# A change to a kernel

A Trainium2 kernel in Tile. Each change is traced through the code before it is run; then its result is given, and at the end why.

## The inputs

From the reference program:

~~~python
D_MODEL = 2048
BATCH = 1
SEQ = 512
DEPTH = 1
D_MIX = D_MODEL
GLA_WIDTH = D_MIX // 2
MLSTM_WIDTH = D_MIX - GLA_WIDTH
GLA_HEADS = 4
MLSTM_HEADS = 4
GLA_DV = GLA_WIDTH // GLA_HEADS
GLA_DK = GLA_DV // 2
MLSTM_DV = MLSTM_WIDTH // MLSTM_HEADS
MLSTM_DQK = MLSTM_DV // 2
GLA_QK = GLA_HEADS * GLA_DK
MLSTM_QK = MLSTM_HEADS * MLSTM_DQK
GLA_LOWRANK = 16
GLA_TAU = 16.0
CONV_WIDTH = 4
CHUNK = 64
D_FF = 4 * D_MODEL
ALPHA = (2.0 * DEPTH) ** 0.25
BETA = (8.0 * DEPTH) ** -0.25
LN_EPS = 1e-5
N_MOD = 6
SPLITS = (GLA_QK, GLA_QK, GLA_WIDTH, GLA_WIDTH, GLA_LOWRANK,
          MLSTM_QK, MLSTM_QK, MLSTM_WIDTH, MLSTM_WIDTH, MLSTM_HEADS, MLSTM_HEADS)
D_IN = sum(SPLITS)
kernel_name = "hybrid_gla_mlstm_deepnorm_adaln"
_first_inputs = setup_inputs
_narrow_inputs = setup_inputs
~~~

The reference program's inputs, by name, type and shape:

~~~text
x: float32 [1, 512, 2048]
c: float32 [1, 2048]
w_ada: float32 [1, 2048, 12288]
b_ada: float32 [1, 12288]
w_in: float32 [1, 2048, 6168]
gla_w_alpha_up: float32 [1, 16, 512]
gla_b_alpha: float32 [1, 512]
gla_norm_g: float32 [1, 1024]
mlstm_conv_w: float32 [1, 4, 1024]
mlstm_conv_b: float32 [1, 1024]
mlstm_b_i: float32 [1, 4]
mlstm_b_f: float32 [1, 4]
mlstm_norm_g: float32 [1, 1024]
w_out: float32 [1, 2048, 2048]
ln1_g: float32 [1, 2048]
ln1_b: float32 [1, 2048]
w_ff1: float32 [1, 2048, 8192]
w_ff2: float32 [1, 8192, 2048]
ln2_g: float32 [1, 2048]
ln2_b: float32 [1, 2048]
~~~

## The kernel

This version passes the check below. Parts that the changes do not touch are left out, as marked.

~~~python
import numpy as np
from contextlib import ExitStack
import concourse.bass as bass
import concourse.tile as tile
from concourse import mybir
from concourse.masks import make_identity
from concourse._compat import with_exitstack
F32 = mybir.dt.float32
F32R = mybir.dt.float32r
I32 = mybir.dt.int32
AF = mybir.ActivationFunctionType
ALU = mybir.AluOpType
PSUM = bass.MemoryType.PSUM
P = 128
S = 512
NT = S // P
D = 2048
KT = D // P
DFF = 4 * D
NH = 4
DV = 256
CB = 512
NCB = D // CB
ALPHA = 2.0 ** 0.25
EPS = 1e-5
SH1, SC1, G1, SH2, SC2, G2 = range(6)
TB, RING = 6, 4
KBLOCKS = (1, 2, 3, 4, 4, 2)
XBLOCKS = 3
KX = sum(KBLOCKS[:XBLOCKS])
GBLOCK = 2
R_GLA = (2.5, 5.0, 4.0, 4.0)
R_BG = (0.5, 1.0, 1.0, 1.7, 1.7, 1.7, 1.7)
R_CONV, R_JOBS, R_ML = 1.2, 2.0, 3.5
R_NORM = (8.0, 3.0)
Y_NORM = (4, 2)
EARLY_SUMS = 2
EXTRA = {mybir.EngineType.SP}
TAU = 16.0
ON_A = ((1, 3), (1, 3), (1, 2, 3), (1, 3))
ON_V = ((3, 3),)
QSCALE = 128.0 ** -0.5
GQ, GK, GV, GR, GA = 0, 512, 1024, 2048, 3072
MQ, MK, MV, MO, MI = 3088, 3600, 4112, 5136, 6160
MANUAL = {mybir.EngineType.DVE, mybir.EngineType.Activation}
# ... lines 46 to 50 left out
):
    nc = tc.nc
    V, A, T, G = nc.vector, nc.scalar, nc.tensor, nc.gpsimd
    const = ctx.enter_context(tc.tile_pool(name="const", bufs=1))
    uy = ctx.enter_context(tc.tile_pool(name="uy", bufs=KT))
    strm = ctx.enter_context(tc.tile_pool(name="strm", bufs=3))
    hdram = ctx.enter_context(tc.tile_pool(name="hdram", bufs=1, space=bass.MemoryType.DRAM))
    side = tc.alloc_tile_pool(name="side", bufs=1, side="right")
    psum = ctx.enter_context(tc.tile_pool(name="psum", bufs=1, space=PSUM))
    turns = {"mm": ["mm"]}
    def mm_bank(name, shape=(P, CB)):
        turns["mm"].append(turns["mm"].pop(0))
        kind = turns["mm"][-1]
        return psum.tile(list(shape), F32, tag=kind, bufs=6 if kind == "mm" else 2, name=name)
    def aux_bank(name):
        return psum.tile([P, CB], F32, tag="aux", bufs=2, name=name)
    ident = const.tile([P, P], F32, name="ident")
    make_identity(nc, ident)
    ones = const.tile([P, P], F32, name="ones")
    G.memset(ones, 1.0)
    neghalf = const.tile([P, 16], F32, name="neghalf")
    G.memset(neghalf, -0.5)
    csb = side.tile([P, D], F32, name="csb")
    DH = D // 2
# ... lines 75 to 78 left out
    def load_cols(name, parts):
        n = sum(r for _, r in parts)
        rt = side.tile([n, P], F32, tag="rawb", bufs=RING, name=name + "_r")
        at = 0
        for ap, r in parts:
            nc.sync.dma_start(rt[at:at + r, :], ap)
            at += r
        tp = aux_bank(name + "_p")
        T.transpose(tp[:, :n], rt, ident[:n, :n])
        ct = const.tile([P, n], F32, name=name + "_c")
        V.tensor_copy(ct, tp[:, :n])
        return ct
    def rows(ap):
        return ap.rearrange("o (j p) -> (o j) p", p=P)
# ... lines 93 to 95 left out
    mod = const.tile([P, 96], F32, name="mod")
    msum = const.tile([P, 2, 96], F32, name="msum")
    def split(hi, lo, src, eng=None):
        A.copy(hi, src)
        (eng or V).tensor_tensor(lo, src, hi, ALU.subtract)
    def raw_unit(src, r0, c0, n, name, nt=2):
        raw = strm.tile([P, 2, CB], F32, tag="raw", bufs=3, name=name)
        nc.sync.dma_start(raw[:, :nt, :n],
                          src[r0:r0 + nt * P, c0:c0 + n].rearrange("(t p) c -> p t c", p=P))
        return raw
    def w_unit(src, r0, c0, n, name, eng=None, nt=2):
        raw = raw_unit(src, r0, c0, n, name + "r", nt)
        hi = strm.tile([P, 2, CB], F32R, tag="hi", name=name + "h")
        lo = strm.tile([P, 2, CB], F32R, tag="lo", name=name + "l")
        A.copy(hi[:, :nt, :n], raw[:, :nt, :n])
        pend.append(lambda: (eng or V).tensor_tensor(lo[:, :nt, :n], raw[:, :nt, :n],
                                                     hi[:, :nt, :n], ALU.subtract))
        if eng:
            settle()
        return hi, lo
    pend = []
    def settle():
        while pend:
            pend.pop(0)()
    def ring_b(name):
        return side.tile([P, DH], F32, tag="rawb", bufs=RING, name=name)
    def ada_load(v, k, h):
        raw, r0 = ring_b(f"wr{v}_{k}_{h}"), (v * KT + k) * P
        nc.sync.dma_start(raw, w_ada[r0:r0 + P, h * DH:(h + 1) * DH])
        return raw
    def ada_sum(raw, v, k, h):
        V.scalar_tensor_tensor(raw, raw, 1.0, csb[:, h * DH:(h + 1) * DH], ALU.mult, ALU.mult,
                               accum_out=msum[:, h, v * KT + k:v * KT + k + 1])
    def mod_cols(vs, k0, n):
        m, h0, h1, c_ = (t.rearrange("p (v k) -> p v k", k=KT)[:, vs, k0:k0 + n]
                         for t in (mod, msum[:, 0], msum[:, 1], cA))
        V.tensor_tensor(m, h0, h1, ALU.add)
        V.tensor_tensor(m, m, c_, ALU.add)
    def modc(v, k):
        return mod[:, v * KT + k:v * KT + k + 1]
    def to_row(v, name):
        tp = aux_bank(name + "p")
        T.transpose(tp[:KT, :P], mod[:, v * KT:(v + 1) * KT], ident)
        r = side.tile([KT, P], F32, name=name + "r")
        A.copy(r, tp[:KT, :P])
        d = hdram.tile([KT, P], F32, name=name)
        nc.sync.dma_start(d, r)
        return d.rearrange("(o j) p -> o (j p)", o=1)
    rowd = {}
    def background():
# ... lines 146 to 148 left out
        for i, (v, k, h) in enumerate(todo):
            ada_sum(raws.pop(0), v, k, h)
            if i + RING - 1 < len(todo):
                raws.append(ada_load(*todo[i + RING - 1]))
            if (k, h) == (KT - 1, 1):
# ... lines 154 to 156 left out
                if v == SH2:
                    flags.add("mods")
            while later and later[0][0] <= i:
                later.pop(0)[1]()
            yield
        while later:
            later.pop(0)[1]()
            yield
    bg = background()
    u_hi, u_lo = [None] * KT, [None] * KT
    def uy_tiles(k, name):
        h = uy.tile([P, S], F32R, tag="h", name=f"{name}h{k}")
        l = uy.tile([P, S], F32R, tag="l", name=f"{name}l{k}")
        return h, l
    def mm_T(bank, whi, wlo, t, j, k, act, last, first=0):
        uh, ul = act[0][k], act[1][k]
        sl = slice(j * P, (j + 1) * P)
        T.matmul(bank, lhsT=whi[:, t, sl], rhs=uh, start=k == first, stop=False)
        T.matmul(bank, lhsT=whi[:, t, sl], rhs=ul, start=False, stop=False)
        T.matmul(bank, lhsT=wlo[:, t, sl], rhs=uh, start=False, stop=k == last)
    def mm_N(bank, whi, wlo, t, tt, k, act, last, first=0):
        uh, ul = act[0][k], act[1][k]
        sl = slice(tt * P, (tt + 1) * P)
        T.matmul(bank, lhsT=uh[:, sl], rhs=whi[:, t, :], start=k == first, stop=False)
        T.matmul(bank, lhsT=uh[:, sl], rhs=wlo[:, t, :], start=False, stop=False)
        T.matmul(bank, lhsT=ul[:, sl], rhs=whi[:, t, :], start=False, stop=k == last)
    seq, ready = [], []
    def issue():
        if seq:
            ready.append(seq.pop(0)())
    def take():
        settle()
        issue()
        return ready.pop(0)
    def plan(src, c0, name, k0=0):
        for kp in range(k0 // 2, KT // 2):
            seq.append(lambda kp=kp: w_unit(src, kp * 2 * P, c0, CB, f"{name}w{kp}"))
    streams, credit, waits, flags = {}, {}, [], set()
    def advance(share):
        settle()
        for w in [w for w in waits if w[0] in flags]:
            waits.remove(w)
            w[1]()
        for name, (gen, rate) in list(streams.items()):
            credit[name] = credit.get(name, 0.0) + rate * share
            while credit[name] >= 1.0:
                credit[name] -= 1.0
                next(gen, None)
    def stream(name, gen, rate):
        streams[name] = (gen, rate)
    def rate(name, r):
        streams[name] = (streams[name][0], r)
    def finish(name):
        for _ in streams.pop(name)[0]:
            pass
    jobs0 = []
    def job_stream():
        while True:
            if jobs0:
                jobs0.pop(0)()
            yield
    def flush_jobs():
        while jobs0:
            jobs0.pop(0)()
    def group(mm, name, act, step=None, js=range(4), k0=0):
        banks = {j: mm_bank(f"{name}b{j}") for j in js}
        for kp in range(k0 // 2, KT // 2):
            hi, lo = take()
            for j in js:
                for t in range(2):
                    mm(banks[j], hi, lo, t, j, 2 * kp + t, act, KT - 1, first=k0)
                advance(0.25)
            if step:
                step(kp)
        return banks
    ypool = tc.alloc_tile_pool(name="ypool", bufs=NT)
    mix = tc.alloc_tile_pool(name="mix", bufs=1)
    def tt2k(name, shape=(P, S)):
        return mix.tile(list(shape), F32, tag="t", bufs=TB, name=name)
    def evac_qk(bank, name, scale=None, pad=0):
        o = mix.tile([P, 516], F32, tag="qk", bufs=8, name=name)
        if pad:
            G.memset(o[:, 0:pad], 0.0)
        if scale is None:
            A.copy(o[:, pad:pad + S], bank)
        else:
            A.activation(o[:, pad:pad + S], bank, AF.Copy, scale=scale)
        return o
    def v_tiles(name):
        vt = [mix.tile([P, NH, 258], F32, tag="v", bufs=NT, name=f"{name}{t}") for t in range(NT)]
        for t in vt:
            G.memset(t[:, :, 256:258], 1.0)
        return vt
    def heads(bank):
        return bank.rearrange("p (h d) -> p h d", d=DV)
    gqk = [[], []]
# ... lines 253 to 256 left out
    y = [ypool.tile([P, D], F32, tag="y", name=f"y{t}") for t in range(NT)]
    def x_T(k, bank):
        xb, i = xbs[k]
        tp = bank(f"up{k}")
        for t in range(NT):
            T.transpose(tp[:, t * P:(t + 1) * P], xb[:, t, i * P:(i + 1) * P], ident)
        return tp
    def u_tile(k, tp=None):
        tp = tp or x_T(k, aux_bank)
        uf = tt2k(f"uf{k}")
        A.activation(uf, tp, AF.Identity, bias=modc(SH1, k), scale=modc(SC1, k))
        u_hi[k], u_lo[k] = uy_tiles(k, "u")
        split(u_hi[k], u_lo[k], uf)
    def ada_start(k0, nk):
        xb = y[1 + len(xbn) % 3].rearrange("p (t c) -> p t c", c=CB)
        nc.sync.dma_start(xb[:, :, :nk * P], xr[:, :, k0 * P:(k0 + nk) * P])
        xbn.append(k0)
        xbs.update((k0 + i, (xb, i)) for i in range(nk))
        todo = [(v, k, h) for k in range(k0, k0 + nk) for v in (SC1, SH1) for h in range(2)]
        raws = [ada_load(*u) for u in todo[:RING - 1]]
        yield
        for i, u in enumerate(todo):
            ada_sum(raws.pop(0), *u)
            if i + RING - 1 < len(todo):
                raws.append(ada_load(*todo[i + RING - 1]))
            yield
        mod_cols(slice(SH1, SC1 + 1), k0, nk)
    wg = mix.tile([P, S], F32, tag="row", bufs=3, name="wg")
    wgr = wg[:, :KT * 24].rearrange("p (k c) -> p k c", c=24)
    gate_w = [mix.tile([P, 8, 48], F32R, tag="row", bufs=3, name=f"gw{i}") for i in range(2)]
    def load_gates():
        with nc.allow_non_contiguous_dma(reason="narrow gate columns"):
            for o, c0, n in ((0, GA, 16), (16, MI, 8)):
                nc.sync.dma_start(wgr[:, :, o:o + n],
                                  w_in[:, c0:c0 + n].rearrange("(k p) c -> p k c", p=P))
    def split_gates():
        for i, w in enumerate(gate_w):
            split(w[:, :, 0:24], w[:, :, 24:48], wgr[:, 8 * i:8 * i + 8])
    def gate_mm(k):
        w = gate_w[k // 8][:, k % 8]
        if k:
            T.matmul(gbank[:24], lhsT=w[:, 0:24], rhs=u_lo[k], start=False, stop=False)
        T.matmul(gbank[:48], lhsT=w, rhs=u_hi[k], start=k == 0, stop=k == KT - 1)
        if not k:
            T.matmul(gbank[:24], lhsT=w[:, 0:24], rhs=u_lo[k], start=False, stop=False)
# ... lines 302 to 305 left out
    gss = mix.tile([P, NH, NT], F32, name="gss")
    grs = mix.tile([P, NH, NT], F32, name="grs")
    acol = mix.tile([P, NT, NH], F32, name="acol")
    ecol = mix.tile([P, NT, NH], F32, name="ecol")
    bif = mix.tile([NH, 2], F32, name="bif")
    gq, gk = gqk
    mlg, cc, sTb = {}, {}, []
    maskbig = const.tile([P, P], F32, name="maskbig")
# ... lines 314 to 316 left out
    keep = const.tile([P, P], I32, name="keep")
    keepf = tt2k("keepf", (P, P))
    G.affine_select(out=keepf, in_=ones, pattern=[[1, P]], compare_op=ALU.is_ge,
                    fill=0.0, base=0, channel_multiplier=-1)
    G.tensor_copy(keep, keepf)
    for i in range(2):
        sTb.append(const.tile([P, P], F32, name=f"sT{i}"))
        G.memset(sTb[i], 0.0)
    def partial(j):
        return y[j][:, CB:2 * CB]
    def front():
        for j in range(1, NT):
            A.copy(partial(j), y[0][:, (1, 0, 2, 3)[j] * CB:][:, :CB])
        with nc.allow_non_contiguous_dma(reason="eight values"):
            nc.sync.dma_start(bif[:, 0:1], b_i.rearrange("o h -> h o"))
            nc.sync.dma_start(bif[:, 1:2], b_f.rearrange("o h -> h o"))
        stream("gla", gla(), R_GLA[0])
    def y_room(i):
        return y[i // 2][:, 1024 + i % 2 * S:1024 + (i % 2 + 1) * S]
    def logs():
        gsum = mix.tile([P, S], F32, tag="row", bufs=3, name="gall")
        A.copy(gsum[:48], gbank[:48])
        glow = y_room(7)[:24]
        nc.sync.dma_start(glow, gsum[24:48])
        wal = ring_b("wal")[:16, :S]
        nc.sync.dma_start(wal, w_alpha)
        zg, zw = (mix.tile([80, S], F32R, tag="row", bufs=3, name=n) for n in ("zg", "zw"))
        G.memset(zg.bitcast(F32), 0.0)
        G.memset(zw.bitcast(F32), 0.0)
        for r in (0, 32):
            A.copy(zw[r:r + 16], wal)
        V.tensor_tensor(zw[64:80], wal, zw[0:16], ALU.subtract)
        cc["C"] = load_cols("cC", [(rows(b_alpha), 4), (rows(gla_g), 8)])
        yield
        V.tensor_tensor(gsum[:24], gsum[:24], glow, ALU.add)
        mi, mf = (tt2k(n, (NH, S)) for n in ("mi", "mf"))
        nc.sync.dma_start(mi, gsum[16:20])
        nc.sync.dma_start(mf, gsum[20:24])
        for r in (0, 64):
            A.copy(zg[r:r + 16], gsum[:16])
        V.tensor_tensor(zg[32:48], gsum[:16], zg[0:16], ALU.subtract)
        yield
        es = [tt2k(f"ge{h}") for h in range(NH)]
        zs = [y_room(h) for h in range(NH)]
        for h in range(NH):
# ... lines 362 to 371 left out
        for _, e in pairs:
            A.activation(e, e, AF.Exp, scale=-1.0)
        yield
        for _, e in pairs:
# ... lines 376 to 382 left out
    def ml_gates():
        mi, lf, gc = cc["mi"], cc["mf"], tt2k("gc", (NH, S))
        for n in range(NT):
            sl = slice(n * P, n * P + P)
            V.tensor_tensor_scan(gc[:, sl], ones[:NH], lf[:, sl], 0.0, ALU.mult, ALU.add)
        V.tensor_tensor(mi, mi, gc, ALU.subtract)
        yield
        mrow, wrow = (tt2k(n, (NH, S)) for n in ("mrow", "wrow"))
        mprev = mix.tile([NH, NT], F32, name="mprev")
        V.memset(mprev[:, 0:1], 0.0)
# ... lines 393 to 404 left out
        A.activation(gc, gc, AF.Exp, scale=-1.0)
        yield
        tps = []
        for src, nm in ((mi, "a"), (gc, "e")):
            tps.append(aux_bank("tp" + nm))
            for n in range(NT):
                T.transpose(tps[-1][:, n * NH:(n + 1) * NH], src[:, n * P:n * P + P],
                            ident[:NH, :NH])
        for tp, dst in zip(tps, (acol, ecol)):
            V.tensor_copy(dst, tp[:, :NT * NH].rearrange("p (n h) -> p n h", h=NH))
        both = [mix.tile([36, S], F32R, tag="row", bufs=3, name=n) for n in ("mhl", "whl")]
        for o, r in zip(both, (mrow, wrow)):
            G.memset(o.bitcast(F32), 0.0)
            A.copy(o[0:NH], r)
        yield
        for o, r in zip(both, (mrow, wrow)):
            V.tensor_tensor(o[32:36], r, o[0:NH], ALU.subtract)
        self_ = tt2k("self", (36, S)).rearrange("p (h c) -> p h c", h=NH)
        G.memset(self_, 0.0)
        for r in (0, 32):
# ... lines 425 to 427 left out
        sel = mix.tile([36, NH, P], F32R, tag="row", bufs=3, name="sel")
        A.copy(sel, self_)
        mrow, wrow = both
        mlg.update(mrow=mrow, wrow=wrow, sel=sel)
        yield
    def gla_prep(h, ops):
# ... lines 434 to 440 left out
        ends = mix.tile([P, 2, NT], F32, tag="ends", bufs=2, name=f"ends{h}")
# ... lines 442 to 447 left out
        k3 = mix.tile([P, NT, 64], F32, tag="k3", bufs=2, name=f"k3_{h}")
        A.activation(k2, c64, AF.Exp, scale=-1.0 / TAU)
# ... lines 450 to 452 left out
        A.activation(q1, c64, AF.Exp, scale=1.0 / TAU)
# ... lines 454 to 461 left out
        dec = mix.tile([P, NT], F32, tag="dec", bufs=2, name=f"dec{h}")
        A.activation(q4, c128, AF.Exp, scale=1.0 / TAU)
        A.copy(dec, q4[:, P - 1::P])
        yield
        V.tensor_tensor(k5, k5, k, ALU.mult)
# ... lines 467 to 469 left out
    def gla_loop(h, q1, k2, k3, q4, k5, dec):
        st = mix.tile([P, 258], F32, tag="st", bufs=2, name=f"gS{h}")
        for n in range(NT):
# ... lines 473 to 475 left out
            T.matmul(sp[:, :P], lhsT=k2[:, sl], rhs=q1[:, sl], start=True, stop=True)
            T.matmul(sp[:64, 64:P], lhsT=k3[:, n, :], rhs=q1[:, n * P + 64:n * P + P],
                     start=True, stop=True)
            if n < NT - 1:
                kp = aux_bank(f"gkT{h}_{n}")
                T.transpose(kp[:, :P], k5[:, sl], ident)
            yield
            sT = sTb[(h * NT + n) % 2]
            V.copy_predicated(sT, keep, sp[:, :P])
            if n < NT - 1:
                kn = mix.tile([P, P], F32, tag="kn", bufs=2, name=f"gkn{h}_{n}")
                A.copy(kn, kp[:, :P])
            yield
            ob = aux_bank(f"go{h}_{n}")
            T.matmul(ob[:, :DV], lhsT=sT, rhs=v, start=True, stop=n == 0)
            if n:
                T.matmul(ob[:, :DV], lhsT=q4[:, sl], rhs=st[:, :DV], start=False, stop=True)
            if n < NT - 1:
                sb = aux_bank(f"gd{h}_{n}")
                T.matmul(sb[:, :DV], lhsT=kn, rhs=v, start=True, stop=True)
            yield
            yo = y[n][:, h * DV:(h + 1) * DV]
            A.copy(yo, ob[:, :DV])
            A.activation(ob[:, :DV], yo, AF.Square, accum_out=gss[:, h, n:n + 1])
            if n == 0:
                V.tensor_copy(st[:, :DV], sb[:, :DV])
            elif n < NT - 1:
                V.scalar_tensor_tensor(st[:, :DV], st[:, :DV], dec[:, n:n + 1], sb[:, :DV],
                                       ALU.mult, ALU.add)
            yield
        V.tensor_scalar(gss[:, h], gss[:, h], 1.0 / DV, EPS, ALU.mult, ALU.add)
        G.tensor_tensor(grs[:, h], gss[:, h], neghalf[:, :NT], ALU.pow)
    def gla():
        yield from logs()
        ops = [[] for _ in range(NH)]
        yield from gla_prep(0, ops[0])
        for h in range(NH):
            flags.add(f"prep{h}")
            other = gla_prep(h + 1, ops[h + 1]) if h + 1 < NH else ml_gates()
            for n, _ in enumerate(gla_loop(h, *ops[h])):
                yield
                if n % 4 == 1:
                    next(other, None)
                    yield
            for _ in other:
                yield
    region = tc.manual_schedule(engines=MANUAL | EXTRA)
    region.__enter__()
    blocks = [(sum(KBLOCKS[:i]), nk) for i, nk in enumerate(KBLOCKS)]
    def groups(i):
        return 5 if i < XBLOCKS else 4
    units = [(i, g, k) for i, (k0, nk) in enumerate(blocks) for g in range(groups(i))
             for k in range(k0, k0 + nk, 2)]
    def start_unit(n):
        if n >= len(units):
            issue()
        else:
            i, g, k = units[n]
            ready.append(w_unit(w_in, k * P, (GQ, GK, GV, GV + CB, MQ)[g], CB, f"sw{g}_{k}",
                                G, min(2, sum(blocks[i]) - k)))
    def start_evac(i, g, j, bank):
        if g < 2:
            if i == 0:
                gqk[g].append(evac_qk(bank, f"gqk{g}{j}"))
                return
            o, src = gqk[g][j][:, :S], bank
        elif g < 4:
            o, src = gv[j][:, 2 * (g - 2):2 * (g - 1), 0:DV], heads(bank)
        else:
            o, src = y[0][:, (1, 0, 2, 3)[j] * CB:][:, :CB], bank
        if i == 0:
            (V.tensor_copy if g == 3 else A.copy)(o, src)
        else:
            V.tensor_tensor(o, o, src, ALU.add)
    gbank = mm_bank("gates")
    gen = ada_start(*blocks[0])
    next(gen)
    tps = [x_T(k, mm_bank) for k in range(KBLOCKS[0])]
    for _ in gen:
        pass
    start_unit(0)
    start_unit(1)
    for k, tp in enumerate(tps):
        u_tile(k, tp)
    for n, (i, g, k) in enumerate(units):
        k0, nk = blocks[i]
        nxt = blocks[i + 1] if i + 1 < len(blocks) else None
        pairs = (nk + 1) // 2
        last = groups(i) * pairs - 1
        at_ = g * pairs + (k - k0) // 2
        if at_ == 0:
            gen = ada_start(*nxt) if nxt else iter(())
            steps = 4 * nxt[1] + 1 if nxt else 0
            share = -(-steps // last)
        if at_ < last:
            start_unit(n + 2)
        if i == GBLOCK and at_ == 0:
            load_gates()
        if i == GBLOCK + 1 and at_ == 0:
            split_gates()
        if nxt is None and at_ == 0:
            for kk in range(k0, KT):
                gate_mm(kk)
            front()
        for _ in range(share):
            next(gen, None)
        if at_ == last and nxt:
            for _ in gen:
                pass
            for kk in range(nxt[0], sum(nxt)):
                u_tile(kk)
        if at_ == last:
            start_unit(n + 2)
        if k == k0:
            banks = [mm_bank(f"st{k0}_{g}_{j}") for j in range(4)]
        hi, lo = ready.pop(0)
        for j in range(4):
            for t in range(min(2, k0 + nk - k)):
                (mm_N if g in (2, 3) else mm_T)(banks[j], hi, lo, t, j, k + t, act_u, k0 + nk - 1,
                                          first=k0)
            if nxt is None and n < len(units) - 1:
                advance(0.25)
        if i > GBLOCK and nxt and at_ == last:
            for kk in range(0 if i == GBLOCK + 1 else k0, k0 + nk):
                gate_mm(kk)
        if k + 2 >= k0 + nk:
            for j in range(4):
                start_evac(i, g, j, banks[j])
    advance(1.0)
    region.__exit__(None, None, None)
    region = tc.manual_schedule(engines=MANUAL)
    region.__enter__()
    mqk = {}
    def conv(i):
        def taps(o, j, out):
            V.scalar_tensor_tensor(out, mqk[i][:, j:j + S], cvw_c[:, j * 8 + i:j * 8 + i + 1], o,
                                   ALU.mult, ALU.add)
        def first():
            o.append(tt2k(f"cv{i}"))
            V.tensor_scalar(o[0], mqk[i][:, 0:S], cvw_c[:, i:i + 1], cvb_c[:, i:i + 1],
                            ALU.mult, ALU.add)
            taps(o[0], 1, o[0])
        def second():
            taps(o[0], 2, o[0])
            taps(o[0], 3, mqk[i][:, 0:S])
        o = []
        jobs0.extend([first, second])
    def qk_evac(i, bank):
        mqk[i] = evac_qk(bank, f"mx{i}", pad=3)
        conv(i)
    cB = load_cols("cB", [(conv_w.rearrange("f (j p) -> (f j) p", p=P), 32),
                          (rows(conv_b), 8), (rows(ml_g), 8),
                          (rows(ln1_g), KT), (rows(ln1_b), KT)])
    cvw_c, cvb_c, mlg_c = cB[:, 0:32], cB[:, 32:40], cB[:, 40:48]
    l1g_c, l1b_c = cB[:, 48:64], cB[:, 64:80]
    glg_c = cc["C"][:, 4:12]
    stream("jobs", job_stream(), 0.0)
    stream("bg", bg, R_BG[0])
    rate("gla", R_GLA[1])
    for g in range(2):
        banks = group(mm_T, f"mqk{g}", act_u, k0=0 if g else KX)
        for j in range(0 if g else NH):
            V.tensor_tensor(banks[j], banks[j], partial(j), ALU.add)
        rate("gla", R_GLA[g + 2])
        rate("bg", R_BG[g + 1])
        for h in range(NH):
            waits.append((f"prep{h}", lambda i=g * NH + h, bank=banks[h]: qk_evac(i, bank)))
        rate("jobs", R_CONV)
    mv = []
    for g in range(2):
# ... lines 646 to 650 left out
        for tt in range(NT):
            A.copy(mv[tt][:, 2 * g:2 * g + 2, 0:DV], heads(banks[tt]))
    def mlstm_head(h):
        mrow, wrow, sel = (mlg[n] for n in ("mrow", "wrow", "sel"))
# ... lines 655 to 658 left out
        yield
        mbc = tt2k(f"mbc{h}")
        A.copy(mbc, mb)
        q, k = mqk[h], mqk[NH + h][:, :S]
        wl = mix.tile([P, NT], F32, tag="wl", bufs=2, name=f"wl{h}")
        V.tensor_copy(wl, wb[:, P - 1::P])
        qw = tt2k(f"qw{h}")
        V.scalar_tensor_tensor(qw, q[:, :S], QSCALE, wb, ALU.mult, ALU.mult)
        yield
        wk = mix.tile([P, NT], F32, tag="wk", bufs=2, name=f"wk{h}")
# ... lines 669 to 676 left out
        A.activation(wt, wt, AF.Exp, scale=-1.0)
        st = mix.tile([P, 258], F32, tag="st", bufs=2, name=f"mC{h}")
        hst = mix.tile([P, NT, 6], F32, tag="hst", bufs=2, name=f"hst{h}")
        hmv = mix.tile([P, NT, 2], F32, tag="hmv", bufs=2, name=f"hmv{h}")
        for n in range(NT):
# ... lines 682 to 689 left out
            sT = mix.tile([P, P], F32, tag="msT", bufs=2, name=f"msT{h}_{n}")
            V.scalar_tensor_tensor(sT, sp[:, :P], QSCALE, wt[:, sl], ALU.mult, ALU.mult)
            if n < NT - 1:
                kn = mix.tile([P, P], F32, tag="kn", bufs=2, name=f"mkn{h}_{n}")
# ... lines 694 to 704 left out
            dd = mix.tile([P, 1], F32, tag="dd", bufs=2, name=f"dd{h}_{n}")
# ... lines 706 to 709 left out
            if n == 0:
                V.tensor_copy(st[:, :DV + 1], sb[:, :DV + 1])
            elif n < NT - 1:
                V.scalar_tensor_tensor(st[:, :DV + 1], st[:, :DV + 1], wl[:, n:n + 1],
                                       sb[:, :DV + 1], ALU.mult, ALU.add)
# ... lines 715 to 719 left out
        hr = mix.tile([P, NT], F32, tag="hr", bufs=2, name=f"hr{h}")
# ... lines 721 to 727 left out
    def gate_y(sg, tt, c0, rs):
        for i in range(2):
            yo, s = y[tt][:, c0 + i * DV:c0 + (i + 1) * DV], sg[:, i * DV:(i + 1) * DV]
            V.scalar_tensor_tensor(yo, yo, rs[i], s, ALU.mult, ALU.mult)
    def gla_gate(g, banks):
        for tt in range(NT):
            A.activation(banks[tt], banks[tt], AF.Silu)
        for tt in range(NT):
            gate_y(banks[tt], tt, g * CB, [grs[:, 2 * g + i, tt:tt + 1] for i in range(2)])
    def ml_gate(g, banks):
        for tt in range(NT):
            A.activation(banks[tt], banks[tt], AF.Sigmoid)
        for tt in range(NT):
            yo = y[tt][:, 1024 + g * CB:1024 + (g + 1) * CB]
            V.tensor_tensor(yo, yo, banks[tt], ALU.mult)
    y_hi, y_lo = [None] * KT, [None] * KT
    def yT(k):
        tp = aux_bank(f"yT{k}")
        for t in range(NT):
            T.transpose(tp[:, t * P:(t + 1) * P], y[t][:, k * P:(k + 1) * P], ident)
        gcol = glg_c[:, k:k + 1] if k < 8 else mlg_c[:, k - 8:k - 7]
        y_hi[k], y_lo[k] = uy_tiles(k, "y")
        A.activation(y_hi[k], tp, AF.Copy, scale=gcol)
        V.scalar_tensor_tensor(y_lo[k], tp, gcol, y_hi[k], ALU.mult, ALU.subtract)
    def ml_heads():
        for h in range(NH):
            yield from mlstm_head(h)
# ... lines 755 to 770 left out
    def mo_step(kp):
        for k in range(2 * kp - 2, 2 * kp):
            if 0 <= k < 12:
                yT(k)
# ... lines 775 to 781 left out
    zp = ctx.enter_context(tc.tile_pool(name="zp", bufs=1))
    ob = tc.alloc_tile_pool(name="ob", bufs=24)
    ff = tc.alloc_tile_pool(name="ff2", bufs=1)
    def layer_stats(st, name):
        mv_ = zp.tile([P, 2], F32, tag="lmv", bufs=4, name=name + "mv")
        V.bn_aggr(mv_, st)
        rs = zp.tile([P, 1], F32, tag="lrs", bufs=4, name=name + "rs")
        V.tensor_scalar(rs, mv_[:, 1:2], EPS, None, ALU.add)
        G.tensor_tensor(rs, rs, neghalf[:, :1], ALU.pow)
        return mv_[:, 0:1], rs
    g1b = [ob.tile([P, CB], F32, tag="s", name=f"g1b{b}") for b in range(NCB)]
    for b in range(NCB):
        nc.sync.dma_start(g1b[b], rowd[G1][0:1, b * CB:(b + 1) * CB].broadcast_to([P, CB]))
    z = zp.tile([P, NCB, NT, CB], F32, name="z")
    st = zp.tile([P, NT, NCB, 6], F32, name="st")
    ab = zp.tile([P, 2, KT], F32, name="ab")
    def blk(b):
        return slice(b * CB, (b + 1) * CB)
    def cols(ap):
        return ap.rearrange("p (b c) -> p b c", c=CB)
    def out_proj(b, tts):
        banks = group(mm_N, f"wo{b}_{tts[0]}", (y_hi, y_lo), js=tts)
        tmps = []
        for tt in tts:
            tmps.append(ff.tile([P, CB], F32, tag="tmp", bufs=4, name=f"ot{b}_{tt}"))
            V.tensor_tensor(tmps[-1], banks[tt], g1b[b], ALU.mult)
        def rest(tmp, zs, o):
            V.scalar_tensor_tensor(zs, zs, ALPHA, tmp, ALU.mult, ALU.add)
            V.bn_stats(o, zs)
        for tt, tmp in zip(tts, tmps):
            jobs0.append(lambda a=(tmp, z[:, b, tt], st[:, tt, b, :]): rest(*a))
    def z_load(b):
        nc.sync.dma_start(z[:, b], x[:, blk(b)].rearrange("(t p) c -> p t c", p=P))
    HB = 256
    KP = KT // 2
    def quarter(pool, tag, name, **kw):
        return pool.tile([P, 2, HB], F32R, tag=tag, name=name, **kw)
    ua = {}
    xd = hdram.tile([S, D], F32, name="xd")
    def norm1(half):
        tts = (2 * half, 2 * half + 1)
        while jobs0:
            jobs0.pop(0)()
            yield
        stats = [layer_stats(st[:, t], f"l1_{t}") for t in tts]
# ... lines 827 to 835 left out
        for k in range(KT + 3):
# ... lines 837 to 841 left out
            if 0 <= k - 1 < KT:
                ufs[k - 1] = u2(half, k - 1, tps.pop(k - 1))
            if 0 <= k - 2 < KT:
                ua[half, k - 2] = u2_tile(half, k - 2)
                A.copy(ua[half, k - 2][:, 0], ufs[k - 2])
            if 0 <= k - 3 < KT:
                q = ua[half, k - 3]
                V.tensor_tensor(q[:, 1], ufs.pop(k - 3), q[:, 0], ALU.subtract)
            if k == 1:
                for t in tts:
                    nc.sync.dma_start(cols(xd[t * P:(t + 1) * P, :]), z[:, :, t])
            yield
    def u2(half, k, tp):
        uf = uft(f"u2f{half}_{k}")[:, :HB]
        sc, sh = ab[:, 0, k:k + 1], ab[:, 1, k:k + 1]
        if k % 2:
            V.tensor_scalar(uf, tp[:, :HB], sc, sh, ALU.mult, ALU.add)
        else:
            A.activation(uf, tp[:, :HB], AF.Identity, bias=sh, scale=sc)
        return uf
    def u2_tile(half, k):
        if half == 0:
            return quarter(ob, "s", f"u1{k}")
        if k % 2 == 0:
            return quarter(pa21, "a21", f"u21{k}", bufs=KP)
        return quarter(uy, "h", f"u22{k}")
    def uft(name):
        return ff.tile([P, CB], F32, tag="tmp", bufs=4, name=name)
# ... lines 870 to 879 left out
    flush_jobs()
    while "mods" not in flags:
        next(bg)
    V.tensor_tensor(ab[:, 0], l1g_c, mod[:, SC2 * KT:(SC2 + 1) * KT], ALU.mult)
# ... lines 884 to 891 left out
    pa21 = tc.alloc_tile_pool(name="pa21", bufs=1, side="right")
    hd = [hdram.tile([CB, S], F32, name=f"hd{n}") for n in range(DFF // CB)]
    def uft(name):
        return pa21.tile([P, HB], F32, tag="uf", bufs=4, name=name)
    def store_h(nb, j, h):
        nc.sync.dma_start(hd[nb][j * P:(j + 2) * P, :].rearrange("(j p) t -> p j t", p=P),
                            h.rearrange("p (j t) -> p j t", j=2))
# ... lines 899 to 925 left out
    def scratch(what, at, n):
        turn[what] = (turn.get(what, -1) + 1) % n
        return zs_[at + turn[what]]
    def f1_relu(banks, later=None):
        hs = [scratch("h", 0, 4) for _ in range(2)]
        def on_v():
            for j in (1, 3):
                V.tensor_scalar(hs[j // 2][:, S:], banks[j], 0.0, None, ALU.max)
        for j in (0, 2):
            A.activation(hs[j // 2][:, :S], banks[j], AF.Relu)
        if later is None:
            on_v()
        else:
            later.append(on_v)
        return hs
    def f1_square(nb, hs):
        for i, h in enumerate(hs):
            A.activation(h, h, AF.Square)
            store_h(nb, 2 * i, h)
    def ln_rows(g_ap, b_ap, b, name, tag="raw"):
        gb = strm.tile([P, 2, CB], F32, tag=tag, bufs=3, name=name)
        for i, ap in enumerate((g_ap, b_ap)):
            nc.sync.dma_start(gb[:, i, :], ap[0:1, blk(b)].broadcast_to([P, CB]))
        return gb
# ... lines 950 to 966 left out
    def sums_hi():
        for q, a in sumq[0]:
            A.copy(q[:, 0], a)
    def sums_lo():
        if sumq:
            for q, a in sumq.pop(0):
                V.tensor_tensor(q[:, 1], a, q[:, 0], ALU.subtract)
    def flat(t):
        return t.rearrange("p a b -> p (a b)")
    def f1_slot(name):
        return scratch("f1", 5, 3)
    def w_combos(raw, name, f_slot):
        b12, b11, b22, b21 = (raw[:, j * HB:(j + 1) * HB] for j in range(4))
        f = f_slot(name + "f")
        t3, n1, t2, t4 = (f[:, j * HB:(j + 1) * HB] for j in range(4))
        V.tensor_tensor(n1, b11, b12, ALU.subtract)
        V.tensor_tensor(t3, b22, b12, ALU.subtract)
        V.tensor_tensor(t2, b22, n1, ALU.add)
        V.tensor_tensor(t4, b21, t2, ALU.subtract)
        return f
    def w_b(name):
        return (f1p.tile([P, 3 * HB], F32R, tag=g, bufs=3, name=name + g) for g in ("bh", "bl"))
    def w_t(name):
        return (flat(strm.tile([P, 2, CB], F32R, tag=g, name=name + g)) for g in ("hi", "lo"))
    def w_ops(bh, bl, th, tl):
        def op(h, l, j):
            return h[:, j * HB:(j + 1) * HB], l[:, j * HB:(j + 1) * HB]
        return {1: op(bh, bl, 0), 3: op(bh, bl, 1), 2: op(bh, bl, 2),
                7: op(th, tl, 0), 5: op(th, tl, 1), 6: op(th, tl, 2), 4: op(th, tl, 3)}
    def w_operands(src, r0, c0, name, between, f_slot):
        raw = flat(raw_unit(src, r0, c0, CB, name))
        bh, bl = w_b(name)
        th, tl = w_t(name)
        A.copy(bh, raw[:, HB:])
        f = w_combos(raw, name, f_slot)
        if between:
            between.pop(0)()
        A.copy(th, f)
        if between:
            between.pop(0)()
        V.tensor_tensor(bl, raw[:, HB:], bh, ALU.subtract)
        V.tensor_tensor(tl, f, th, ALU.subtract)
        return w_ops(bh, bl, th, tl)
    first = []
    def first_unit():
        raw = flat(raw_unit(w_ff1, 0, 2 * CB, CB, "f1_2_0"))
        th, tl = w_t("f1_2_0")
        f = w_combos(raw, "f1_2_0", f1_slot)
        split(th, tl, f)
        first.extend((raw, th, tl))
    def first_rest():
        raw, th, tl = first
        bh, bl = w_b("f1_2_0")
        split(bh, bl, raw[:, HB:])
        return w_ops(bh, bl, th, tl)
# ... lines 1022 to 1031 left out
    f1p = tc.alloc_tile_pool(name="f1p", bufs=1, side="right")
    ORDER = (1, 2, 3, 7, 5, 6, 4)
    def assign(kinds):
        free, out, odd = {"h": 16, "l": 16, "s": NS}, [], False
        for kind in kinds:
            want = ("hhhhlll", "hhhllll")[odd] if kind == "S" else "hhll"
            odd ^= kind == "S"
            if want.count("h") > free["h"] or want.count("l") > free["l"]:
                n = len(want)
                want = ("s" * min(n, free["s"]) + "h" * free["h"] + "l" * free["l"])[:n]
            for g in want:
# ... lines 1043 to 1046 left out
    NS = 17
    CHUNKS = ["SCSCSCSC", "SCSSCSSC", "SCSCSCSC", "CCCCCC"]
    SLOTS = [assign(kinds) for kinds in CHUNKS]
    def slot(g, name):
        if g in ("h", "l"):
            return uy.tile([P, S], F32R, tag=g, name=name)
        return ff3.tile([P, S], F32R, tag="s", bufs=NS, name=name)
    def halves(t):
        return t.rearrange("p (e t) -> p e t", e=2)
    def f_slot(name):
        if zfree:
            return scratch("f", 6, 2)
        return ff3.tile([P, 2 * CB], F32, tag="f", bufs=2, name=name)
    hraws = {}
    def h_raw(ft, place=None):
        if ft in hraws:
            return hraws.pop(ft)
        if place is None:
            raw = strm.tile([P, 2, S], F32, tag="raw", bufs=3, name=f"hr{ft}")
        else:
            raw = zs_[place].rearrange("p (t c) -> p t c", t=2)
        r0 = ft % 4 * P
        nc.sync.dma_start(raw, hd[ft // 4][r0:r0 + 2 * P, :].rearrange("(t p) c -> p t c", p=P))
        return raw
    def fetch(ft, place):
        hraws[ft] = h_raw(ft, place)
    def h_split(src, tags, name):
        h, l = (slot(g, f"{name}{e}") for e, g in enumerate(tags))
        split(h, l, src)
        return h, l
    def h_operands(kind, ft, tags):
        raw = h_raw(ft)
# ... lines 1079 to 1092 left out
        def op(q, j):
            return tuple(t[:, j * HB:(j + 1) * HB] for t in q)
        return {1: (a1[:, :HB], a1[:, HB:]), 2: op(a2, 0), 4: op(a2, 1), 5: op(s12, 0),
                6: op(s12, 1), 7: op(s34, 0), 3: op(s34, 1)}
    def w_plain(r0, c0, name):
        raw = raw_unit(w_ff2, r0, c0, CB, name)
        hi, lo = (strm.tile([P, 2, CB], F32R, tag=g, name=name + g) for g in ("hi", "lo"))
        split(hi, lo, raw)
        return hi, lo
    units, ft = [], 0
    for c, kinds in enumerate(CHUNKS):
        for b in range(NCB):
            units += [(c, b, p, kind, ft + 2 * p) for p, kind in enumerate(kinds)]
        ft += 2 * len(kinds)
    tail = ft
    hops = {}
    def load(c, p):
        if c < len(CHUNKS) and p < len(CHUNKS[c]):
            ft = sum(2 * len(k) for k in CHUNKS[:c]) + 2 * p
            hops[ft] = h_operands(CHUNKS[c][p], ft, SLOTS[c][p])
    def prepare2(n):
        if n < len(units):
            c, b, p, kind, ft = units[n]
            name = f"f2_{b}_{ft}"
            if kind == "S":
                ahead.append(w_operands(w_ff2, ft * P, b * CB, name, waiting, f_slot))
            else:
                ahead.append(w_plain(ft * P, b * CB, name))
    zfree = [True]
    ahead, waiting = [], []
    def prepare(n):
        nb, i = divmod(n, KP)
        if nb < DFF // CB:
            ahead.append(w_operands(w_ff1, i * 2 * P, nb * CB, f"f1_{nb}_{i}", waiting, f1_slot))
        else:
            prepare2(n - DFF // CB * KP)
    LOOK, EARLY = 2, (2, 3)
    rest = []
    hs = f1_relu(banks, rest)
    ahead.append(first_rest())
    rest.pop()()
    prepare(2 * KP + 1)
    f1_square(1, hs)
    turns["mm"] = ["aux"] * 2 + ["mm"] * 6
    for nb in range(2, DFF // CB):
        pb = {m: mm_bank(f"fp{nb}_{m}", (P, 2, HB)) for m in ORDER}
        for i in range(KP):
            prepare(nb * KP + i + LOOK)
            ops = ahead.pop(0)
            for m in ORDER if (nb, i) != (2, 0) else ORDER[3:] + ORDER[:3]:
                (wh, wl), q = ops[m], us[i][m]
# ... lines 1144 to 1157 left out
        lo_, hi_ = slice(0, HB), slice(HB, S)
        A.copy(p1, pb[1])
        A.copy(h2[:, :, lo_], pb[3])
        V.tensor_tensor(h1[:, :, lo_], p1, pb[2], ALU.add)
        V.tensor_tensor(u2, p1, pb[6], ALU.add)
# ... lines 1163 to 1167 left out
        def relu(gs=(g2, g1)):
            for g in gs:
                A.activation(g, g, AF.Relu)
        def square(nb=nb, gs=(g2, g1)):
            for g, j in zip(gs, (0, 2)):
                A.activation(g, g, AF.Square)
                store_h(nb, j, g)
        waiting += [relu, square]
    ob.release()
    ff3 = ctx.enter_context(tc.tile_pool(name="ff3", bufs=1))
    def f3_slot(name):
        return ff3.tile([P, S], F32, tag="s", bufs=NS, name=name)
    def last_load(b, x2, t):
        x2.append(f3_slot(f"x2_{b}_{t}"))
        nc.sync.dma_start(x2[t], xd[t * P:(t + 1) * P, blk(b)])
    act, w2 = ([], []), {}
    def tail_h(i):
        for h, l in h_operands("C", tail + 2 * i, "ssss"):
            act[0].append(h)
            act[1].append(l)
    def tail_w(b, i):
        raw = raw_unit(w_ff2, (tail + 2 * i) * P, b * CB, CB, f"wl{b}_{i}")
        for t in range(2):
            V.tensor_tensor(raw[:, t, :], raw[:, t, :], g2b[b], ALU.mult)
        for t in range(2):
            w2[b, 2 * i + t] = h_split(raw[:, t, :], "hl", f"wl{b}_{i}_{t}_")
    def last_x2(x2, gb, t):
        V.tensor_tensor(x2[t], x2[t], gb[:, 0, :], ALU.mult)
        V.tensor_tensor(x2[t], x2[t], gb[:, 1, :], ALU.add)
    def last_z(b, x2, t):
        zs = z[:, b, t]
        V.tensor_tensor(zs, zs, g2b[b], ALU.mult)
        V.scalar_tensor_tensor(zs, x2[t], ALPHA, zs, ALU.mult, ALU.add)
    def part(pb, m, j):
        if m in (1, 5, 6, 7):
            return pb[m][:, j]
        return pb["C"][j + 2 * (m == 4)][:, (m != 3) * HB:(1 + (m != 3)) * HB]
    def seven(pb, ops, hq, first, last):
        for m in ORDER:
            (wh, wl), (qh, ql) = ops[m], hq[m]
            own = m in (1, 5, 6, 7)
            for j in range(2):
                o, sl = part(pb, m, j), slice(j * P, (j + 1) * P)
                T.matmul(o, lhsT=qh[:, sl], rhs=wh,
                         start=first and (j == 0 if own else m != 3), stop=False)
                T.matmul(o, lhsT=qh[:, sl], rhs=wl, start=False, stop=False)
                T.matmul(o, lhsT=ql[:, sl], rhs=wh, start=False, stop=last and own and j == 1)
    def plain(pb, ops, hq, first, last):
        hi, lo = ops
        for t in range(2):
            qh, ql = hq[t]
            for tt in range(NT):
                o, sl = pb["C"][tt], slice(tt * P, (tt + 1) * P)
                for cl in ((slice(0, HB), slice(HB, CB)) if first and t == 0 and tt > 1
                           else (slice(0, CB),)):
                    T.matmul(o[:, cl], lhsT=qh[:, sl], rhs=hi[:, t, cl], start=False, stop=False)
                T.matmul(o, lhsT=qh[:, sl], rhs=lo[:, t], start=False, stop=False)
                T.matmul(o, lhsT=ql[:, sl], rhs=hi[:, t], start=False, stop=last and t == 1)
    def f2_tmp(name):
        return ff3.tile([P, 2, CB], F32, tag="tmp", bufs=2, name=name)
    jobs = {}
    def at(n, fn):
        jobs.setdefault(n, []).append(fn)
    def evac1(pb, q, name):
        up, down = (f2_tmp(f"{name}{j}") for j in range(2))
        (u2, p1), (c22, u3) = ((q_[:, :, :HB], q_[:, :, HB:]) for q_ in (up, down))
        A.copy(p1, pb[1])
        V.tensor_tensor(u2, p1, pb[6], ALU.add)
        V.tensor_tensor(u3, u2, pb[7], ALU.add)
        V.tensor_tensor(u2, u2, pb[5], ALU.subtract)
        V.tensor_tensor(c22, u3, pb[5], ALU.subtract)
        q += [up, down]
    def evac2(pb, q, c, b):
        for tt in range(NT):
            s_ = q[tt // 2][:, tt % 2]
            V.tensor_tensor(s_ if c else z[:, b, tt], s_, pb["C"][tt], ALU.add)
    def evac3(q, b, tt):
        V.tensor_tensor(z[:, b, tt], z[:, b, tt], q[tt // 2][:, tt % 2], ALU.add)
    g2b = []
    for n, (c, b, p, kind, ft) in enumerate(units):
        kinds = CHUNKS[c]
        mixed, np_ = "S" in kinds, len(kinds)
        if p == 0:
            if mixed:
# ... lines 1252 to 1274 left out
            if c == 0 and b == 0:
                for i, place in zip(range(4, np_), (4, 5, 2, 3)):
                    at(n + i // 6 * 3, lambda i=i, place=place: fetch(2 * i, place))
                for i in range(len(EARLY), np_):
                    at(n + i - len(EARLY), lambda i=i: load(0, i))
                relu, square = waiting
                waiting.clear()
# ... lines 1282 to 1285 left out
            if b == NCB - 1:
                for i in range(len(kinds)):
                    at(n + 2 + i * 3 // 2, lambda c=c, i=i: load(c + 1, i))
        for fn in jobs.pop(n, ()) if n < 3 else ():
            fn()
        prepare2(n + LOOK)
        for fn in jobs.pop(n, ()):
            fn()
        if mixed:
            if kind == "S":
                seven(pb, ahead.pop(0), hops[ft], p == 0, p == kinds.rindex("S"))
            else:
                plain(pb, ahead.pop(0), hops[ft], p == kinds.index("C"), p == np_ - 1)
            if p == max(kinds.rindex("S"), np_ - 2):
                evac1(pb, q, f"fq{c}_{b}_")
# ... lines 1301 to 1304 left out
        else:
            hi, lo = ahead.pop(0)
            for tt in range(NT):
                for t in range(2):
# ... lines 1309 to 1319 left out
    for n in sorted(jobs):
        for fn in jobs.pop(n):
            fn()
    tot = zp.tile([P, NT, NCB], F32, name="tot")
    sqs = zp.tile([P, NT, NCB], F32, name="sqs")
    gbs = [ln_rows(ln2_g, ln2_b, b, f"ln2r{b}", "hi" if b < 2 else "lo") for b in range(NCB)]
    mus, rss, nms = [], [], []
    def column(tag, t):
        return zp.tile([P, 1], F32, tag=tag, bufs=4, name=f"l2{tag}{t}")
# ... lines 1329 to 1343 left out
    def last_mean(t):
        mu, nmu = column("lmu", t), column("lnmu", t)
        V.tensor_reduce(mu, tot[:, t], mybir.AxisListType.X, ALU.add)
        V.tensor_scalar(nmu, mu, -1.0 / D, None, ALU.mult)
        V.tensor_scalar(mu, mu, 1.0 / D, None, ALU.mult)
        for b in range(NCB):
            sq = f2_tmp(f"sq{t}_{b}")[:, 0]
            A.activation(sq, z[:, b, t], AF.Square, bias=nmu, accum_out=sqs[:, t, b:b + 1])
        mus.append(mu)
    def last_scale(t):
        if t < NT - 1:
            rs = column("lrs", t)
            V.tensor_reduce(rs, sqs[:, t], mybir.AxisListType.X, ALU.add)
            V.tensor_scalar(rs, rs, 1.0 / D, EPS, ALU.mult, ALU.add)
            G.tensor_tensor(rs, rs, neghalf[:, :1], ALU.pow)
        else:
            mu, rs = layer_stats(st[:, t], f"l2_{t}")
            mus.append(mu)
        rss.append(rs)
    def last_norm(t, bs):
        if t == len(nms):
            nms.append(column("lnm", t))
            V.tensor_scalar(nms[t], mus[t], rss[t], -1.0, ALU.mult, ALU.mult)
# ... lines 1367 to 1391 left out
_INS = ["x", "c", "w_ada", "b_ada", "w_in", "gla_w_alpha_up", "gla_b_alpha", "gla_norm_g",
        "mlstm_conv_w", "mlstm_conv_b", "mlstm_b_i", "mlstm_b_f", "mlstm_norm_g", "w_out",
        "ln1_g", "ln1_b", "w_ff1", "w_ff2", "ln2_g", "ln2_b"]
_DROP = ("x", "w_ada", "w_in", "gla_w_alpha_up", "mlstm_conv_w", "w_out", "w_ff1", "w_ff2")
def kernel(**inputs):
# ... lines 1397 to 1401 left out
    for name in _INS:
# ... lines 1403 to 1409 left out
        args.append(nc.dram_tensor(f"in_{name}_dram", a.shape, mybir.dt.from_np(a.dtype),
                                   kind="ExternalInput").ap())
    args.append(nc.dram_tensor("out_0_dram", (S, D), F32, kind="ExternalOutput").ap())
# ... lines 1413 to 1417 left out
~~~

## The check

Each version is built for the chip and then run in the instruction-level simulator with its race detector on. The run must end, and the outputs must be finite and agree with the reference within bounds. A version can fail by a data race, a semaphore race, a deadlock, NaN or inf, wrong values, a read of memory that it has not written, or a refusal by the build. The simulator fills memory that was never written with NaN and refuses most reads of bytes that still belong to an earlier tile. Tile gives a tile its slot at its first write; tiles of one tag take their slots in the order in which the code first writes them, while other ready work may be reordered; a deadlock over slots is found when the kernel is built.

## Change 1, to the kernel above

~~~diff
--- before.py
+++ after.py
@@ -533,6 +533,11 @@
             i, g, k = units[n]
             ready.append(w_unit(w_in, k * P, (GQ, GK, GV, GV + CB, MQ)[g], CB, f"sw{g}_{k}",
                                 G, min(2, sum(blocks[i]) - k)))
+    adds = []
+    def start_adds():
+        while adds:
+            o, tmp = adds.pop(0)
+            V.tensor_tensor(o, o, tmp, ALU.add)
     def start_evac(i, g, j, bank):
         if g < 2:
             if i == 0:
@@ -545,8 +550,14 @@
             o, src = y[0][:, (1, 0, 2, 3)[j] * CB:][:, :CB], bank
         if i == 0:
             (V.tensor_copy if g == 3 else A.copy)(o, src)
+        elif g == groups(i) - 1:
+            V.tensor_tensor(o, o, src, ALU.add)
         else:
-            V.tensor_tensor(o, o, src, ALU.add)
+            tmp = tt2k(f"se{i}_{g}_{j}")
+            if 2 <= g < 4:
+                tmp = heads(tmp)
+            A.copy(tmp, src)
+            adds.append((o, tmp))
     gbank = mm_bank("gates")
     gen = ada_start(*blocks[0])
     next(gen)
@@ -579,6 +590,7 @@
             front()
         for _ in range(share):
             next(gen, None)
+        start_adds()
         if at_ == last and nxt:
             for _ in gen:
                 pass
~~~

### Trace

1. Hunks in diff order.
   - Hunk 1 adds the list `adds` and `start_adds()`, which issues the queued `V.tensor_tensor(o, o, tmp, ALU.add)`.
   - Hunk 2 changes `start_evac` for blocks i ≥ 1. The last group keeps the direct add from PSUM. Each other group takes four `tt2k` tiles (pool `mix`, tag "t", `TB` = 6 slots of [128,512] F32), fills them by `A.copy` from the bank, and queues the adds.
   - Hunk 3 calls `start_adds()` in each unit, after the `next(gen, None)` steps and before `u_tile`.

2. Operands. `A.copy` reads PSUM and writes SBUF, and the add has two SBUF inputs, both starting at partition 0. For g = 2 and 3, `heads(tmp)` is [128,2,256], matching `heads(bank)` and `gv[j][:, 2*(g-2):2*(g-1), 0:DV]`. All dtypes are F32. These operands are legal.

3. Is an add lost or late? In block 1 (nk = 2, five groups of one unit), g = 0 queues four adds and the next unit flushes them. g = 4 is direct, so the list is empty at the end of the block. In block 3 (nk = 4, groups of two units), the flush falls in the first unit of the next group. In the last block g = 3 is direct, and g = 2 is flushed in the g = 3 unit. Every `o` is therefore complete by the end, and `front()` reads `y[0]`, whose last update (i = 2, g = 4) is direct. No sum is missed.

4. Slots in blocks 1 to 4. Other users of "t" there are `uf{k}` from `u_tile`, each issued after `start_adds()` and consumed inside `split`. At most four `se` tiles are pending, and their adds enter the V queue before any `uf`. `keepf` is read once, by `G.tensor_copy`. Six slots suffice here.

5. Slots in the last block (i = 5, k0 = 14, nk = 2, four groups of one unit). Here `front()` starts `gla`, and `advance(0.25)` adds 0.25 × 2.5 = 0.625 credit per j, except in the final unit.
   - Unit g = 0: credits 0.625, 1.25, 0.875, 1.5, so steps 1 and 2.
   - Unit g = 1: 1.125, 0.75, 1.375, 1.0, so steps 3, 4 and 5.
   - Unit g = 2: 0.625, 1.25, 0.875, 1.5, so steps 6 and 7.

6. Which "t" tiles does `gla` hold then? Step 2 writes `mi, mf = (tt2k(n, (NH, S)) ...)` by DMA. `ml_gates` later takes `cc["mi"]` and `cc["mf"]`, apparently these same tiles, and runs only as `other` for h = 3. After g = 0 the count is 2 + 4 `se` = 6, which just fits, and the flush in unit g = 1 frees four.

7. Step 3 then makes `es = [tt2k(f"ge{h}") for h in range(NH)]`: 2 + 4 = 6, all slots. At the end of unit g = 1, `start_evac` needs four more before any later `gla` step is issued. Could `es` be finished by step 5? The printed `yield` after `AF.Exp` splits their use, and a further `for _, e in pairs:` follows. The yields among the left-out lines of `logs` decide the exact count.

8. A constraint from passing code helps. `gla_prep(0)` reads `k`, and the final add into `gk` comes in the evacuation of g = 1, after step 5. So in the passing version `logs`, plus any of prep before its first read of `gk`, fills at least steps 3 to 5. That makes live `es` at that point likely, though prep's left-out lines keep it from being certain.

9. Suppose `es` were done anyway. Group g = 2 again needs four tiles after step 7. Then `gla_prep(0)` would have begun, with products such as `k2`, `q1`, `q4` and `k5` held until `gla_loop`. Their allocations are in left-out lines. With `mi` and `mf` held, any one further live "t" tile leaves fewer than four slots.

10. What does a missing slot mean? The region is `manual_schedule` over `MANUAL | EXTRA`, which holds DVE and Activation, so their order is the written one. The blocked `A.copy(tmp, src)` would wait for the release of an `es` or prep tile, whose last reader is an A or V instruction behind it: for `es`, the `Exp` on A or what follows. That closes a cycle, found at build.

11. Other places. PSUM banks are freed by the `A.copy`, sooner than before. No semaphore is written by hand. `gk` and `gv` are flushed before the advances that follow them, so values would stay right if it built.

12. Weighing: data flow and operands hold. The fault is the pressure on "t" in the last block, where four extra tiles per group meet `mi`, `mf` and the four `es`, or the prep tiles, in six slots under fixed order. Left-out yields keep it short of certain. The forecast is a slot deadlock when the kernel is built.

Verdict before the run: it deadlocks (chance of passing: 14 in 100).

### Result

The version deadlocked.

~~~text
DeadlockException: Deadlock detected!
Tile mv0_3291 (needed by I-3295, InstMemset from kernel.py::248) is waiting for a slot of tag 'v' of pool 'mix' (bufs=4); all of that tag's slots are held by gv0_102, gv1_103, gv2_104, gv3_105.
Tile mx0_2413 (needed by I-2414, InstMemset from kernel.py::239) is waiting for a slot of tag 'qk' of pool 'mix' (bufs=8); all of that tag's slots are held by gqk00_211, gqk01_213, gqk02_215, gqk03_217, gqk10_250, gqk11_252, gqk12_254, gqk13_256.
Tile wr2_2_0_2439 (needed by I-2440, InstDMACopy from kernel.py::124) is waiting for a slot of tag 'rawb' of pool 'side' (bufs=4); all of that tag's slots are held by wr2_0_0_2226, wr2_0_1_2228, wr2_1_0_2230, wr2_1_1_2345.
Tile st14_3_2_2043 (needed by I-2057, InstMatmult from kernel.py::180) is waiting for a slot of tag 'mm' of pool 'psum' (bufs=6); all of that tag's slots are held by st14_2_0_1983, st14_2_1_1984, st14_2_2_1985, st14_2_3_1986, st14_3_0_2041, st14_3_1_2042.
Tile mqk0w7r_2232 (needed by I-2233, InstDMACopy from kernel.py::103) is waiting for a slot of tag 'raw' of pool 'strm' (bufs=3); all of that tag's slots are held by mqk0w4r_2036, mqk0w5r_2101, mqk0w6r_2171.
Tile se5_2_0_2024 (needed by I-2025, InstTensorCopy from kernel.py::559) is waiting for a slot of tag 't' of pool 'mix' (bufs=6); all of that tag's slots are held by ge0_1932, ge1_1933, ge2_1934, ge3_1935, mf_1898, mi_1897.
If the tiles on a line above must be live at the same time, raise bufs= for their tag or give some of them another tag.
  line 1425, in kernel: with tile.TileContext(nc) as tc:
~~~

## Trying a fix

Step 12 found this pressure. On tag 't', `mi`, `mf` and `ge0` to `ge3` fill `bufs=6`; `se5_2_0` waits at the `A.copy` of i = 5, g = 2, not g = 1. The other five lines likely follow. Keep that group's direct add; g = 0 and 1 already fit.

~~~diff
--- before.py
+++ after.py
@@ -551,5 +551,5 @@
         if i == 0:
             (V.tensor_copy if g == 3 else A.copy)(o, src)
-        elif g == groups(i) - 1:
+        elif g >= groups(i) - (2 if i == len(blocks) - 1 else 1):
             V.tensor_tensor(o, o, src, ALU.add)
         else:
~~~

In the last block g = 2 and g = 3 now add straight from PSUM and take no 't' tile, so `gla` meets no `se` tile once all four `es` tiles are live. Blocks 1 to 4 and the last block's g = 0 and 1 keep the copies, which the failing build had already placed. After that the order is that of the passing kernel. The remaining risk is a second fault that the deadlock hid, such as one seen only in simulation; it looks small. Chance of passing: 90 in 100.

The patched version passed the check.

The run confirms that the last block has room for the `se` tiles of g = 0 and 1 and that no second fault lay behind the deadlock; the patched version was not run on a chip. The patch cures the fault: for g = 2 of that block it restores the direct add of the passing kernel, and so gives up the copy out of PSUM and the deferred add there. The groups that keep the copies still take their turns for the slots of "t", which the passing kernel did not need. No other printed place needs mending.

## Why change 1 failed

The case turns on the tag's slot count, `TB` = 6, and on the written order of Activation and the vector engine inside `manual_schedule`. In that order a copy that waits for a slot holds back every later instruction of its engine and, when all six slots are held by `mi`, `mf` and the four `ge` tiles, with them the uses that would free one. Before the change `start_evac` added straight from PSUM in every block after the first, took no "t" tile, and so could not wait on `gla` for a slot.

On a chip. The build stops while the instructions are being ordered, so no program exists and nothing reaches a chip.

The trace in hindsight. The forecast was right, and steps 6, 10 and 12 hold its cause.

The place was wrong. Step 7, "2 + 4 = 6, all slots", counts `es` at the `tt2k` call, but a slot is given at first write. Step 8, "live `es` at that point likely", did not decide it: group g = 1 got its slots. The patched version bears out that g = 1 got its slots, since it keeps the temporaries of g = 0 and 1 and passes.

Step 9's supposition that `es` were done did not arise: all four were still held at g = 2. Steps 7 to 9 rested on left-out lines of `logs` and `gla_prep`.

To carry over. When an evacuation gains temporaries from a shared tag in a manually ordered region, count that tag's live tiles at each first write, including those of every generator that `advance` runs between the groups.
